# A change to a kernel

A Trainium2 kernel in raw Bass. Each change is traced through the code before it is run; then its result is given, and at the end why.

## The inputs

From the reference program:

~~~python
D_MODEL = 1024
BATCH = 1
SEQ = 512
DEPTH = 2
MEM_LEN = 256
EPS = 1e-6
SSM_HEADS = 16
SSM_HEAD_DIM = 64
D_SSM = SSM_HEADS * SSM_HEAD_DIM
SSM_GROUPS = 4
SSM_STATE = 128
SSM_CONV = 4
SSM_CHUNK = 128
CONV_CH = D_SSM + 2 * SSM_GROUPS * SSM_STATE
MLA_HEADS = 16
QK_NOPE = 64
QK_ROPE = 32
V_DIM = 64
Q_LORA = 384
KV_LORA = 256
D_ATTN = MLA_HEADS * V_DIM
ROPE_THETA = 10000.0
Q_BLOCK = 128
D_MIX = D_SSM + D_ATTN
_O1 = D_SSM
_O2 = _O1 + CONV_CH
_O3 = _O2 + SSM_HEADS
_O4 = _O3 + Q_LORA
_O5 = _O4 + KV_LORA
D_IN = _O5 + QK_ROPE
IN_SPLITS = (_O1, _O2, _O3, _O4, _O5)
MEM_HEADS = 4
MEM_HEAD_DIM = D_MODEL // MEM_HEADS
D_FF = 2816
FFN_CONV = 3
CTX_LEN = 256
GRID_W = 64
N_MIXERS = 3
HEAD_DIM = 64
N_HEADS = D_MODEL // HEAD_DIM
N_KV_HEADS = max(1, N_HEADS // 4)
NA_WIN_H = 8
NA_WIN_W = 16
NA_QCOLS = 16
NA_KCOLS = NA_QCOLS + NA_WIN_W
SWA_RADIUS = 128
D_FF_2 = ((8 * D_MODEL // 3 + 127) // 128) * 128
CONV_W = 3
RMS_EPS = 1e-6
NEG_INF = -1e30
def setup_inputs(seed=0):
    out = dict(first_inputs(seed))
    for name, value in second_inputs(seed + 1).items():
        if name != "x":
            out[name + "_2"] = value
    return out
def setup_inputs(seed=0):
    import zlib
    import numpy as np
    out = dict(_drawn_inputs(seed))
    spreads = {}
    factors = {'ssm_norm': 3.758,
     'q_norm': 4.401,
     'attn_out_norm': 3.351,
     'norm_mem_q': 8.0,
     'norm_mem_kv': 8.0,
     'norm_ffn': 3.464,
     'ffn_conv_b': 3.363,
     'g_attn_2': 8.0,
     'g_ffn_2': 6.501,
     'na_g_q_2': 8.0,
     'na_g_k_2': 8.0,
     'na_rpb_2': 6.698,
     'swa_g_q_2': 8.0,
     'swa_g_k_2': 8.0,
     'swa_sink_2': 8.0,
     'ffn_conv_b_2': 6.983}
    for name, (base, spread) in spreads.items():
        noise = np.random.default_rng([zlib.crc32(name.encode()), seed]).standard_normal(out[name].shape)
        drawn = base * np.exp(spread * noise) if base else spread * noise
        out[name] = jnp.asarray(drawn.astype(out[name].dtype))
    for name, factor in factors.items():
        out[name] = (out[name] * factor).astype(out[name].dtype)
    return out
~~~

## The kernel

This version passes the check below. Parts that the changes do not touch are left out, as marked.

~~~python
from contextlib import ExitStack
import numpy as np
import concourse.bass as bass
from concourse import mybir
F32 = mybir.dt.float32
F32R = mybir.dt.float32r
I32 = mybir.dt.int32
ALU = mybir.AluOpType
ACT = mybir.ActivationFunctionType
AX = mybir.AxisListType
P = 128
SEQ, CTX, DM = 512, 256, 1024
LAYERS = 2
KD = DM // P
QB = SEQ // P
EPS = 1e-6
SSM_HEADS, SSM_DIM, GROUPS, STATE = 16, 64, 4, 128
PER_GROUP = SSM_HEADS // GROUPS
XBC = (SSM_HEADS * SSM_DIM + 2 * GROUPS * STATE) // P
TAPS = 4
NOPE, ROPE, VD = 64, 32, 64
QL, KVL = 384 // P, 256 // P
MLA_HEADS, PAIRS = 16, 8
MEM = 256
MEM_HEADS = 4
FF = 2816 // P
FTAPS = 3
HEADS, HD, KV_HEADS = 16, 64, 4
# ... lines 29 to 69 left out
    at, tile, split, chunk = {}, 0, 0, 0
# ... lines 71 to 79 left out
    at, n = {}, 0
    def add(name, k):
        nonlocal n
        at[name] = n
# ... lines 84 to 100 left out
def build(nc, a_stream, a_x, a_mem, a_ctx, a_pos, a_cols, a_const, a_bias, a_mod, a_out):
    L, n_tiles = place_linears()
    COL, n_cols = columns()
    with ExitStack() as stack:
# ... lines 105 to 127 left out
        arena = sb("arena", [P, ARENA])
# ... lines 129 to 154 left out
        ps = stack.enter_context(nc.psum_tensor("ps", [P, 8, 512], F32))
        psf = ps[:, :, :].rearrange("p b n -> p (b n)")
        def cut(at, *shape, of=arena):
            n = int(np.prod(shape))
            assert at + n <= ARENA
            v = of[:, at:at + n]
            return v if len(shape) == 1 else v.rearrange(
                "p (" + " ".join("abc"[:len(shape)]) + ") -> p " + " ".join("abc"[:len(shape)]),
                **{k: s for k, s in zip("abc", shape)})
        def cut_parts(at, *shape):
            return cut(at, *shape, of=arena_parts)
        def K(name):
            return const[:, CONST_AT[name]:CONST_AT[name] + P]
        def col(key, i=0):
            return cols[:, bass.ds(COL[key] + i, 1)] if not isinstance(i, int) else cols[:, COL[key] + i:COL[key] + i + 1]
        ident, ones = K("ident"), K("ones")
        xbc = cut(0, XBC, SEQ)
        z = cut(8192, KD, SEQ)
        w_high, w_rest = cut_parts(18432, 2, TILE), cut_parts(20480, 2, TILE)
        small = cut(12288, SMALL, SEQ)
        qT = cut(15872, 4, SEQ)
        kT = cut(17920, 4, SEQ)
# ... lines 177 to 185 stand in the diff
            return spare[k // 4][0:16, k % 4, :]
        cbm = spare[0]
        btok = hc[:, 0:6, :].rearrange("p a b -> p (a b)").rearrange("p (g c n) -> p g c n", g=GROUPS, c=3)
        ecs, mdec = sq, conv
        cs_h = [prob[:, 0, 0:512], prob[:, 1, 0:512], probT[:, 0, 0:512], probT[:, 1, 0:512]]
        mod_tile = [spare[0][:, 0:2, :], spare[0][:, 2:4, :], sq[:, 0:2, :], sq[:, 2:4, :]]
        mod_acc = [ps[:, 5 + v, :] for v in range(2)]
        mod_whole = [spare[1][:, v, :] for v in range(2)]
        m_in = cut(14336, KD, MEM)
        m_h, m_rest = cut_parts(16384, KD, MEM), cut_parts(12288, KD, MEM)
        m_q = cut(4096, KD, SEQ)
        m_k = cut(8192, KD, MEM)
        m_v = cut(10240, 2, DM)
        glu = cut(0, FF, SEQ)
# ... lines 200 to 212 left out
        q2 = cut(0, KD, SEQ)
        k2 = cut(4096, KD, SEQ + CTX)
        v2 = cut(10240, 6, DM)
        v2_swa = cut(7168, 6, KV_HEADS * HD)
        qc2 = cut(16384, KD, CTX)
        v2_shifted = nc.alloc_sbuf_tensor_at("v2_shifted", [P, 3, DM], F32, offset=place["rstd"])
        na_prob = [quarters[:, 2 * s:2 * s + 2, :].rearrange("p a b -> p (a b)") for s in range(2)]
        na_probT = [cut(20480 + 1024 * s, 1024) for s in range(2)]
        swa_prob = [cut(8704 + 1024 * s, 1024) for s in range(2)]
        swa_probT = [cut(11264 + 1024 * s, 1024) for s in range(3)]
        bias_of = [t[:, :, :].rearrange("p a b -> p (a b)").rearrange("p (a b k) -> p a b k", a=2, b=QB) for t in (sq, conv)]
        S = {}
        for name in ("mem_in", "pos_in", "cols_in", "const_in", "tables_in", "ctx_in", "stored", "tile_used", "lin_free",
                     "sq_ready", "sq_added", "norm_mm", "mixed", "squared_gain", "final_done", "turned_sum", "spread", "var_ready", "std_ready", "newton", "rstd_ready", "normed", "modded",
                     "conv_base", "conv_tap", "xbc_ready", "silu_ready", "glu_ready",
                     "h_half", "h_ready", "raw_half", "raw_used", "tile_half", "half_ready", "rest_ready", "gh_ready", "g_ready", "ang", "trig", "rope_done", "kpe_mul", "kpe_ready", "q_proj", "q_evac", "k_evac", "v_evac", "o_evac",
# ... lines 229 to 238 stand in the diff
        mod_landed = [sem(f"mod_landed{i}") for i in range(MOD_TILES)]
        x_in = [sem(f"x_in{k}") for k in range(KD)]
        def wait(eng, name, value):
            if not isinstance(value, int) or value > 0:
                eng.wait_ge(S[name] if isinstance(name, str) else name, value)
        def repeat(eng, count, body, tail=False, head=1):
            for i in range(head if count > 2 else 1):
                body(i)
            if count == 2:
# ... lines 248 to 291 left out
        def pre_high_act(act, pre, ready, chunks):
            for k in chunks:
                for name, value in ready(k):
                    wait(act, name, value)
                act.activation(pre.high[k], x[:, k, :], ACT.Identity, scale=pre.gain_of(k)).then_inc(S["pre_high"], 1)
        def pre_rest_dve(dve, pre, chunks):
            for k in chunks:
                dve.wait_ge(S["pre_high"], pre.at + k + 1)
                dve.scalar_tensor_tensor(out=pre.rest[k], in0=x[:, k, :], scalar=pre.gain_of(k), in1=pre.high[k].bitcast(F32),
                                         op0=ALU.mult, op1=ALU.subtract).then_inc(S["pre_rest"], 1)
        def pre_scale_dve(dve, pre, lin, nm, to, name):
            dve.tensor_copy(rstd[:, :], nm.rows()).then_inc(S["pre_rows"], 1)
            dve.wait_ge(S["pre_rows"], pre.at // KD + 1)
# ... lines 305 to 307 left out
        def squares_act(act, nm, src, ready, chunks=None, before={}):
            for k in chunks or range(nm.n):
                if k in before:
                    before[k]()
                if k == 0:
                    wait(act, "norm_mm", nm.mm0)
                for name, value in ready(k):
                    wait(act, name, value)
                if k >= 4 and nm.adds:
                    act.wait_ge(S["sq_added"], nm.add0 + max(1, k - 4))
                elif k >= 4:
                    act.wait_ge(S["norm_mm"], nm.mm0 + k - 3)
                act.activation(sq[:, k % 4, :nm.w], src(k), ACT.Square).then_inc(S["sq_ready"], 1)
        def squares_pool(pool, nm, chunks=None):
# ... lines 322 to 329 left out
        def norm_pe(pe, nm, only=None):
            wait(pe, "std_ready", nm.i)
            wait(pe, "var_ready", nm.exact0)
            parts = [(std[:, :nm.w], "sq_added", nm.add0 + nm.adds)] if nm.adds else []
            parts += [(sq[:, k % 4, :nm.w], "sq_ready", nm.sq0 + k + 1) for k in range(nm.adds + bool(nm.adds), nm.n)]
            for n, (part, name, value) in enumerate(parts):
                if only and n not in only:
                    continue
                pe.wait_ge(S[name], value)
                if nm.turned is None:
                    mm = pe.matmul(ps[:, nm.bank, :nm.w], ones, part, start=n == 0, stop=n == len(parts) - 1)
                else:
                    c = nm.columns
                    weights = ones[:, 0:1] if c == 1 else pair_of_ones[:, n, :]
                    for t in range(nm.w // P):
                        at = (n * 4 + t) * c
                        mm = pe.matmul(ps[:, nm.bank, at:at + c], part[:, t * P:(t + 1) * P], weights, start=True, stop=True)
                mm.then_inc(S["norm_mm"], 1)
            assert len(parts) == nm.sums
# ... lines 349 to 360 left out
        def root_act(act, nm):
# ... lines 362 to 367 left out
            act.activation(root, total, ACT.Sqrt, bias=col("eps"), scale=1.0 / nm.features).then_inc(S["std_ready"], 1)
# ... lines 369 to 399 left out
        def scale_dve(dve, nm, src, gain_of, dst, chunks=None, ready=lambda k: ()):
            for k in chunks or range(nm.n):
                for name, value in ready(k):
                    wait(dve, name, value)
                dve.scalar_tensor_tensor(out=dst(k), in0=src(k), scalar=gain_of(k), in1=nm.rows(), op0=ALU.mult,
                                         op1=ALU.mult).then_inc(S["normed" if nm.counted else "final_done"], 1)
# ... lines 406 to 410 left out
        def split_dve(dve, nm, src, gain_of, high, rest, shift=None, moved=None, chunks=None, before=None, inverse=True):
# ... lines 412 to 414 left out
            def scale(k):
# ... lines 416 to 418 left out
            def leave(k):
                dve.wait_ge(S["half_ready"], nm.half0 + k + 1)
                to, top = rest(k), high(k).bitcast(F32)
                if moved:
                    ins = dve.tensor_tensor(to, moved(k), top, ALU.subtract)
                elif shift:
                    ins = dve.scalar_tensor_tensor(out=to, in0=slot(nm, k), scalar=shift(k), in1=top, op0=ALU.add,
                                                   op1=ALU.subtract)
                else:
                    ins = dve.tensor_tensor(to, slot(nm, k), top, ALU.subtract)
                ins.then_inc(S["rest_ready"], 1)
# ... lines 430 to 437 left out
        def high_act(act, nm, high, shift=None, moved=None, chunks=None):
            for k in chunks or range(nm.n):
                act.wait_ge(S["normed"], nm.normed0 + k + 1)
                to, of_ = high(k), slot(nm, k)
                if moved:
                    wait(act, "rest_ready", nm.half0 + k - 3)
                    act.activation(by_columns(moved(k), False), by_columns(of_, True), ACT.Identity, bias=shift(k))
                    act.activation(by_columns(to, False), by_columns(of_, True), ACT.Identity, bias=shift(k)).then_inc(S["half_ready"], 1)
                elif shift:
                    act.activation(to, of_, ACT.Identity, bias=shift(k)).then_inc(S["half_ready"], 1)
# ... lines 448 to 535 left out
                            pe.wait_ge(S["raw_used"], lin.tile0 + m + 1)
# ... lines 537 to 557 left out
                    pe.wait_ge(S["raw_used"], lin.tile0 + m + 1)
# ... lines 559 to 624 left out
        def linear_each(eng, lin, op, half=None, tail=False, head=1, ahead=0):
# ... lines 626 to 656 left out
                        pe.wait_ge(S["raw_used"], lin.tile0 + t + 1)
# ... lines 658 to 698 left out
        def heads_of(a):
            return slice(a * HD, (a + 1) * HD)
        def att_pe(pe, A, p, half, par, first, last, fill={}):
# ... lines 702 to 751 left out
        def att_dve(dve, A, p, half, par, first, last, then={}):
# ... lines 753 to 781 left out
        def att_act(act, A, p, half, par, first, last, then={}):
# ... lines 783 to 837 left out
        lat_high, lat_rest = lat_spaces[:QL + KVL], lat_spaces[QL + KVL:]
        mw_space = hc_parts[:, 0:6, :].rearrange("p a b -> p (a b)")
        SECTIONS = [(0, QL * P), (QL * P, 2 * QL * P), (2 * QL * P, (2 * QL + KVL) * P)]
        mw_high = [mw_space[:, 0:QL * P], mw_space[:, 2 * QL * P:3 * QL * P], rstd_parts[:, 0:KVL * P]]
        mw_rest = [mw_space[:, QL * P:2 * QL * P], mw_space[:, 3 * QL * P:4 * QL * P], rstd_parts[:, KVL * P:2 * KVL * P]]
# ... lines 843 to 865 left out
                pool.tensor_tensor(mw_rest[section], ring[:, t % RING, slice(*SECTIONS[section])], mw_high[section].bitcast(F32), ALU.subtract)                    .then_inc(S["raw_used" if section == 2 else "mw_rest"], 1)
        def mla_units(l):
            return [MlaUnit(l, p, n) for p in range(PAIRS) for n in range(MLA_UNITS)]
        def mla_project(pe, l, p, par):
# ... lines 870 to 890 left out
            def keys():
                pe.wait_ge(S["q_evac"], 2 * i + 1)
                if p >= FIRST_SPLIT:
                    pe.wait_ge(S["raw_used"], lin.tile0 + 2 * p + 1)
# ... lines 895 to 897 left out
                    mm.then_inc(S["k_proj"], 1)
# ... lines 899 to 913 left out
        def mla_pe(pe, l):
            units = mla_units(l)
            first = U_MLA[l]
            pe.wait_ge(S["normed"], N[l]["kv"].done)
# ... lines 918 to 1013 left out
        def mla_act(act, l):
            units = mla_units(l)
            lin = L["mla", l]
            def evac_k(p):
                par = p % 2
                if p >= FIRST_SPLIT:
                    act.wait_ge(S["k_proj"], l * (PAIRS - FIRST_SPLIT) + p - FIRST_SPLIT + 1)
                else:
                    act.wait_ge(S["raw_used"], lin.tile0 + p * 2 + 1)
# ... lines 1023 to 1026 left out
                act.wait_ge(S["raw_used"], lin.tile0 + p * 2 + 2)
# ... lines 1028 to 1031 left out
            def exps(un):
# ... lines 1033 to 1035 left out
                act.activation(un.prob, un.scores, ACT.Exp, bias=nmax[:, un.c], accum_out=psum_of[:, un.c]).then_inc(S["p_done"], 1)
# ... lines 1037 to 1058 left out
        def mla_squares_pool(pool, nm, l):
# ... lines 1060 to 1069 left out
            for k in range(QL + KVL):
                pool.wait_ge(S["lat_high"], l * (QL + KVL) + k + 1)
                pool.tensor_tensor(lat_rest[k], small[:, k, :], lat_high[k].bitcast(F32), ALU.subtract).then_inc(S["lat_rest"], 1)
# ... lines 1073 to 1079 left out
        def rope_dve(dve):
# ... lines 1081 to 1085 left out
            def chain(ins):
                step[0] += 1
                ins.then_inc(S["ang"], 1)
# ... lines 1089 to 1118 left out
        def dt_act(act, l):
            a0, d0 = 9 * l, 15 * l
            def exponent():
# ... lines 1122 to 1126 left out
                act.activation(row_of(2), row_of(1), ACT.Exp, scale=-1.0).then_inc(S["dt_a"], 1)
                act.activation(decay_a[:, :], cols[r16, COL["a_log", l]:COL["a_log", l] + 1], ACT.Exp).then_inc(S["dt_a"], 1)
# ... lines 1129 to 1131 left out
            def ends():
                act.wait_ge(S["dt_d"], d0 + 14)
                for c in range(QB):
                    end = c * P + P - 1
                    act.activation(row_of(1)[:, c * P:(c + 1) * P], row_of(7)[:, c * P:(c + 1) * P], ACT.Exp, scale=-1.0,
                                   bias=row_of(7)[:, end:end + 1]).then_inc(S["dt_a"], 1)
            return exponent, log, ends
        def dt_dve(dve, l):
# ... lines 1140 to 1156 left out
            for c in range(QB):
                cc = slice(c * P, (c + 1) * P)
                after(10, lambda: dve.tensor_tensor_scan(row_of(7)[:, cc], ones[r16, :], row_of(2)[:, cc], 0.0, ALU.mult, ALU.add))
            dve.wait_ge(S["tcol"], l + 1)
            dve.tensor_copy(tcols[:, :, :], ps[:, 4, 0:192].rearrange("p (k n) -> p k n", k=3)).then_inc(S["dt_d"], 1)
        def dt_pe(pe, l):
            pe.wait_ge(S["dt_a"], 9 * (l + 1))
            for kind, row in enumerate((0, 7, 1)):
                for c in range(QB):
                    at = (kind * QB + c) * 16
                    mm = pe.transpose(ps[:, 4, at:at + 16], row_of(row)[:, c * P:(c + 1) * P], ident[r16, 0:16])
            mm.then_inc(S["tcol"], 1)
        def tcol(kind, c, h0, hn):
            return tcols[:, kind, :].rearrange("p (c h) -> p c h", h=16)[:, c, h0:h0 + hn]
        CC = slice(0, QB)
        def ssd_pe(pe, l):
            pe.wait_ge(S["xbc_ready"], XBC * (l + 1))
            for j in range(KD):
                if j >= 2:
                    pe.wait_ge(S["xd_evac"], l * KD + j - 1)
                for c in range(QB):
                    mm = pe.transpose(ps[:, j % 2, c * P:(c + 1) * P], xbc[:, j, c * P:(c + 1) * P], ident)
                mm.then_inc(S["xs_t"], 1)
            pe.wait_ge(S["o_evac"], MLA_HEADS * (l + 1))
            for g in range(GROUPS):
                if g >= 2:
                    pe.wait_ge(S["b_evac"], l * GROUPS + g - 1)
                for c in range(QB - 1):
                    mm = pe.transpose(ps[:, 2 + g % 2, c * P:(c + 1) * P], xbc[:, KD + g, c * P:(c + 1) * P], ident)
                mm.then_inc(S["b_t"], 1)
            for g in range(GROUPS):
                if g >= 2:
                    pe.wait_ge(S["cb_evac"], l * GROUPS + g - 1)
                for c in range(QB):
# ... lines 1191 to 1201 stand in the diff
                        pe.wait_ge(S["t_ready"], at)
# ... lines 1203 to 1235 stand in the diff
                act.activation(btok[:, g, :, :], ps[:, 2 + g % 2, 0:384].rearrange("p (c n) -> p c n", c=3), ACT.Copy)\
                   .then_inc(S["b_evac"], 1)
            root_act(act, N[l]["attn"])
            for g in range(GROUPS):
                at = l * SSM_HEADS + g * PER_GROUP
                if g > 0:
                    act.wait_ge(S["prev_step"], 5 * (l * GROUPS + g))
                for r in range(PER_GROUP):
# ... lines 1244 to 1258 stand in the diff
            attention_highs(act, l, GROUPS - 1)
        def attention_highs(act, l, g):
            for k in (2 * g, 2 * g + 1):
# ... lines 1262 to 1267 stand in the diff
            dve.wait_ge(S["dt_d"], 15 * (l + 1))
            for j in range(KD):
                dve.wait_ge(S["xs_t"], l * KD + j + 1)
                dve.tensor_tensor(xd[:, :, j * P:(j + 1) * P].rearrange("p c (h d) -> p c h d", h=2),
                                  ps[:, j % 2, :].rearrange("p (c h d) -> p c h d", c=QB, h=2),
                                  tcol(0, CC, 2 * j, 2).unsqueeze(3).to_broadcast([P, QB, 2, 64]), ALU.mult).then_inc(S["xd_evac"], 1)
            for g in range(GROUPS):
                dve.wait_ge(S["cb_done"], l * GROUPS + g + 1)
                dve.tensor_tensor(cbm[:, g, :].rearrange("p (c n) -> p c n", c=QB), ps[:, 4 + g % 2, :].rearrange("p (c n) -> p c n", c=QB),
                                  K("lower").unsqueeze(1).to_broadcast([P, QB, P]), ALU.mult).then_inc(S["cb_evac"], 1)
            for g in range(GROUPS):
# ... lines 1279 to 1316 stand in the diff
                for c in range(QB - 1):
                    ins = pool.tensor_tensor(xd2[:, c, :].rearrange("p (h d) -> p h d", h=4),
# ... lines 1319 to 1329 stand in the diff
                    act.wait_ge(S["xbc_ready"], l * XBC + i * 4 + (j - 3))
                act.activation(conv[:, j, :], ps[:, j, :], ACT.Identity, bias=col(("conv_b", l), m),
                               scale=col(("conv_w", l), m + (TAPS - 1) * XBC)).then_inc(S["conv_base"], 1)
                act.wait_ge(S["lin_free"], L["xbc", l].chunk0 + m + 1)
                act.activation(xbc[:, m, :], conv[:, j, :], ACT.Silu).then_inc(S["xbc_ready"], 1)
            linear_each(act, L["xbc", l], op, high)
        CB_FIRST = [l * (XBC + 2 * FF) for l in range(LAYERS)]
        CB_UP = [CB_FIRST[l] + XBC for l in range(LAYERS)]
# ... lines 1338 to 1340 left out
        at = 0
        for l in range(LAYERS):
            TAPS_AT["xbc", l] = at
# ... lines 1344 to 1349 left out
        def taps_dve(dve, lin, base0, taps0, width, taps, then=None, half=None, head=1):
            inner = len(taps) - 1
            def op(i, j, m):
                dve.wait_ge(S["conv_base"], base0 + m + 1)
                for n, (w, shift) in enumerate(taps):
                    if n:
                        dve.wait_ge(S["conv_tap"], taps0 + m * inner + n)
                    if shift > 0:
                        to, of = conv[:, j, shift:width], ps[:, j, 0:width - shift]
                    else:
                        to, of = conv[:, j, 0:width + shift], ps[:, j, -shift:width]
                    dve.scalar_tensor_tensor(out=to, in0=of, scalar=w(m), in1=to, op0=ALU.mult, op1=ALU.add)\
# ... lines 1362 to 1366 left out
        def up_act(act, lin, key_w, key_b, base_tap, pair0, width, down, then=None, head=1, pre=None):
            def op(i, j, m):
                if pre and isinstance(i, int) and i == 0 and j < 2:
                    act.wait_ge(S["pre_scaled"], pre.scaled + j + 1)
                if not (isinstance(i, int) and i == 0):
                    act.wait_ge(S["glu_ready"], pair0 + i * 2 + (j // 2 - 1))
                act.activation(conv[:, j, :width], ps[:, j, :width], ACT.Identity, bias=col(key_b, m),
                               scale=col(key_w, m + base_tap * 2 * FF)).then_inc(S["conv_base"], 1)
# ... lines 1375 to 1403 left out
        D_AT, at = {}, 0
# ... lines 1405 to 1420 left out
                        pe.wait_ge(S["raw_used"], lin.tile0 + n + 1)
# ... lines 1422 to 1457 left out
        def down_dve(dve, key, to, width, gate=None, then={}, split=False):
            lin = L[key]
            def add(half):
                for m in range(4 * half, 4 * half + 4):
                    if gate is None:
                        ins = dve.tensor_tensor(to[:, m, :], to[:, m, :], ps[:, m, :width], ALU.add)
                    else:
                        ins = dve.scalar_tensor_tensor(out=to[:, m, :], in0=ps[:, m, :width], scalar=gate(m), in1=to[:, m, :],
                                                       op0=ALU.mult, op1=ALU.add)
                    ins.then_inc(S["lin_free"], 1)
# ... lines 1468 to 1490 left out
        def residual_dve(dve, lin, to, width, gate=None, then=None, half=None):
            def op(i, j, m):
                if gate is None:
                    ins = dve.tensor_tensor(to[:, m, :], to[:, m, :], ps[:, j, :width], ALU.add)
                else:
                    ins = dve.scalar_tensor_tensor(out=to[:, m, :], in0=ps[:, j, :width], scalar=gate(m), in1=to[:, m, :],
                                                   op0=ALU.mult, op1=ALU.add)
                ins.then_inc(S["lin_free"], 1)
# ... lines 1499 to 1505 left out
        def mod_load(act, l, g, j):
            at = group_at(l, g)
            wait(act, "mod_step", at * STEPS + 4 * (j + 1) - STEPS)
            src = a_mod[l, g, j] if isinstance(g, int) else a_mod[l, bass.ds(g, 1), j].rearrange("g p n -> (g p) n")
            act.dma_start(mod_tile[j].rearrange("p a b -> p (a b)"), src).then_inc(mod_landed[j], 16)
        def mod_tile_dve(dve, l, g, j):
            at = group_at(l, g)
            dve.wait_ge(mod_landed[j], at * 16 + 16)
            for kk in range(2):
                for v in range(2):
                    n, k = 4 * j + 2 * kk + v, 2 * j + kk
                    part, last = mod_tile[j][:, kk, :], n >= STEPS - 2
                    wait(dve, "mod_step", at * STEPS + (n - 1))
                    if last:
                        wait(dve, "mod_summed", at)
                    if n < 2:
                        dve.tensor_scalar(mod_acc[v], part, cond[:, k, v:v + 1], None, ALU.mult).then_inc(S["mod_step"], 1)
                    else:
                        dve.scalar_tensor_tensor(out=mod_whole[v] if last else mod_acc[v], in0=part, scalar=cond[:, k, v:v + 1],
                                                 in1=mod_acc[v], op0=ALU.mult, op1=ALU.add).then_inc(S["mod_step"], 1)
        def mod_sum_pe(pe, l, g):
            at = group_at(l, g)
            pe.wait_ge(S["mod_step"], at * STEPS + STEPS)
# ... lines 1529 to 1532 left out
            mm.then_inc(S["mod_summed"], 1)
        def mod_add_dve(dve, l, g):
            at = group_at(l, g)
            dve.wait_ge(S["mod_summed"], at + 1)
            if isinstance(g, int):
                to, bias = mod[:, l, 4 * g:4 * g + 4, :], cols[:, COL["b_mod", l] + 4 * g:COL["b_mod", l] + 4 * g + 4]
            else:
                to, bias = mod[:, l, bass.ds(g * 4, 4), :], cols[:, bass.ds(g * 4 + COL["b_mod", l], 4)]
# ... lines 1541 to 1579 left out
        def copy_act(act, lin, to, width, func=ACT.Copy, scale=1.0, then={}, skip=0):
            def op(i, j, m):
                if skip and isinstance(m, int) and m < skip:
                    return
                if skip and isinstance(m, int) and m == skip:
                    act.wait_ge(S["lin_free"], lin.chunk0 + skip)
                act.activation(to(m), ps[:, j, :width], func, scale=scale).then_inc(S["lin_free"], 1)
# ... lines 1587 to 1632 left out
        def mem_pass(l):
            def units(p, half, par):
                out = []
                for hd in range(MEM_HEADS):
                    for b in range(QB):
                        qs = slice(b * P, (b + 1) * P)
                        out.append(dict(
# ... lines 1640 to 1642 left out
                            out=[(ps[:, 2 * (hd % 2) + c, qs],
                                  lambda kb, hd=hd, c=c: m_v[:, kb, hd * 256 + c * P:hd * 256 + (c + 1) * P]) for c in range(2)]))
# ... lines 1645 to 1661 left out
        N = []
        for l in range(LAYERS):
            N.append(dict(mix=Norm(KD, SEQ, DM, True, bank=5, tail=4 if l else 0, turned=4), q=Norm(QL, SEQ, QL * P, True, halves=False),
                          kv=Norm(KVL, SEQ, KVL * P, True, bank=5, halves=False),
                          attn=Norm(KD, SEQ, DM, True, bank=6, pooled=True, halves=False), ssm=Norm(KD, SEQ, DM, True, tail=0, turned=5),
# ... lines 1667 to 1680 left out
        QK_AT, at = {}, 0
# ... lines 1682 to 1697 left out
        def qk_act(act, key, width, scaled):
            q0 = QK_AT[key]
            scale, bias = (1.0, "hd_eps") if scaled else (1.0 / HD, "eps")
# ... lines 1701 to 1725 left out
        class Duo:
# ... lines 1727 to 1742 left out
            def cut(self, tiles, n):
                un = self.units[n]
                return tiles[n % len(tiles)][:, 0:un.step * len(un.heads)].rearrange("p (a k) -> p a k", a=len(un.heads))[:, :, 0:un.w]
# ... lines 1746 to 1753 left out
        def duo_pe(pe, D):
# ... lines 1755 to 1789 left out
            N = len(D.units)
# ... lines 1791 to 1804 left out
        def duo_exps_act(act, D, n):
# ... lines 1806 to 1809 left out
            for i, a in enumerate(un.heads):
                ins = act.activation(D.cut(D.prob, n)[:, i, :], D.scores(n)[:, i, :], ACT.Exp, bias=top2[:, un.block % 2, a:a + 1],
# ... lines 1812 to 1850 left out
        NA = Duo(U_NA, INV_NA, na_blocks(), na_prob, na_probT, "na_evac", [("lin_free", L["v", 0].chunk0 + 1)],
# ... lines 1852 to 1868 left out
        def na_dve(dve):
# ... lines 1870 to 1886 left out
            N = len(NA.units)
# ... lines 1888 to 1899 left out
        def na_act(act):
# ... lines 1901 to 1904 left out
            N = len(NA.units)
# ... lines 1906 to 1956 left out
        SWA = Duo(U_SWA, INV_SWA, swa_blocks(), swa_prob, swa_probT, "swa_evac",
# ... lines 1958 to 1961 left out
        def swa_dve(dve):
# ... lines 1963 to 1990 left out
            N, per = len(SWA.units), len(SWA.units) // PAIRS
# ... lines 1992 to 2001 left out
        def swa_act(act):
            def high_of_pair(p):
                o_high_act(act, O_SWA + p, "swa_evac", (p + 1) * SWA_UNITS, o_high[:, p, :], h[:, p, :])
            N, per = len(SWA.units), len(SWA.units) // PAIRS
            for n in range(N + 1):
                if n < N:
                    un = SWA.units[n]
                    duo_exps_act(act, SWA, n)
                    for a in un.heads:
                        ins = act.activation(esink[:, un.block % 2, a:a + 1], cols[:, COL["sink"] + 2 * un.of.p + a:COL["sink"] + 2 * un.of.p + a + 1],
# ... lines 2012 to 2020 left out
        def of(t, w=None):
            return (lambda k: t[:, k, :]) if w is None else (lambda k: t[:, k, 0:w])
# ... lines 2023 to 2179 left out
        def _(dve):
            for l in range(LAYERS):
# ... lines 2182 to 2192 left out
                taps_dve(dve, L["xbc", l], CB_FIRST[l], TAPS_AT["xbc", l], SEQ, conv_taps(l))
# ... lines 2194 to 2208 left out
                if l == 0:
                    dve.wait_ge(S["cond_ready"], 1)
# ... lines 2211 to 2229 left out
            dve.tensor_scalar(nsink[:, :], cols[:, COL["sink"]:COL["sink"] + HEADS], -1.0, None, ALU.mult).then_inc(S["nsink_ready"], 1)
            for l in range(LAYERS):
                n = N2[l]
                if l == 0:
                    def end(k):
# ... lines 2235 to 2271 left out
        def _(act):
# ... lines 2273 to 2276 left out
            act.dma_start(posi[:, :], a_pos.to_broadcast([P, SEQ])).then_inc(S["pos_in"], 16)
            def down_squares(nm, src, lin, at=12):
                return {at + k: lambda k=k: squares_act(act, nm, src, freed(lin), [k]) for k in range(4)}
            for l in range(LAYERS):
                n = N[l]
                if l == 0:
                    act.wait_ge(S["const_in"], 16)
                    act.activation(root_t[:, 0:1], ones[:, 0:1], ACT.Sqrt)
                    squares_act(act, n["mix"], X, lambda k: [(x_in[k], 16)])
                    first_high(act, L["small", l])
                    act.wait_ge(S["cols_in"], 16)
                else:
                    squares_act(act, n["mix"], X, freed(L["down", l - 1]), range(4, KD))
# ... lines 2290 to 2297 left out
                else:
                    copy_act(act, L["small", l], lambda m: small[:, m, :], SEQ, skip=2)
                xbc_act(act, l)
                def latent_q():
                    squares_act(act, n["q"], of(small), lambda k: ())
                def latent_kv():
                    root_act(act, n["q"])
                    squares_act(act, n["kv"], lambda k: small[:, QL + k, :], lambda k: ())
                exponent, log, ends = dt_act(act, l)
                copy_act(act, L["z", l], lambda m: z[:, m, :], SEQ, ACT.Silu,
# ... lines 2308 to 2314 stand in the diff
                    return lambda: squares_act(act, n["mkv"], of(m_in), lambda k: [("mem_in", 16 * (l + 1))], chunks)
                def residuals(*chunks):
                    return lambda: squares_act(act, n["mq"], X, freed(L["out", l]), chunks)
                def both(*work):
                    return lambda: [w() for w in work]
                def scan(*chunks):
                    return lambda: high_act(act, n["ssm"], of(z_high), chunks=chunks)
                highs(act, L["out", l], {
                    1: both(lambda: root_act(act, n["ssm"]), scan(0, 1, 2)), 2: scan(3, 4, 5), 3: scan(6, 7), 4: memory(*range(KD)),
# ... lines 2324 to 2335 left out
                def outputs(k):
                    squares_act(act, n["ffn"], X, freed(L["mo", l]), [k])
                    pre_high_act(act, PRE["up", l], freed(L["mo", l]), [k])
                highs(act, L["mo", l], {k: lambda k=k: outputs(k) for k in range(KD)})
# ... lines 2340 to 2500 left out
    half, rot = ROPE // 2, np.r_[ROPE // 2:ROPE, 0:ROPE // 2]
# ... lines 2502 to 2508 left out
        for at in (64, 96):
# ... lines 2510 to 2512 left out
        put(("xbc", l), tiles_of(w[:, o[0]:o[1]]))
# ... lines 2514 to 2556 left out
    at, n = columns()
# ... lines 2558 to 2601 left out
    half = HD // 2
# ... lines 2603 to 2613 left out
def pack_bias(rpb):
    t = np.arange(SEQ)
    row, col = by_columns(t)
# ... lines 2617 to 2650 left out
~~~

## The check

Each version is built for the chip and then run in the instruction-level simulator with its race detector on. The run must end, and the outputs must be finite and agree with the reference within bounds. A version can fail by a data race, a semaphore race, a deadlock, NaN or inf, wrong values, a read of memory that it has not written, or a refusal by the build. The simulator fills memory that was never written with NaN and refuses most reads of bytes that still belong to an earlier tile.

## Change 1, to the kernel above

~~~diff
--- before.py
+++ after.py
@@ -177,9 +177,9 @@
         vT = cut(19968, 2 * QB, V1)
         dt_raw = small[:, QL + KVL, :]
         xd = cut(12288, QB, 1024)
-        prevs = cut(16384, 3, 256)
+        prevs_of = [cut(20480, 3, 256), cut(16384, 3, 256)]
+        skip = cut(21248, 2, P)
         xd2 = cut(17152, 3, 256)
-        ytmp = cut(17920, SEQ)
         tcols = cut(22528, 3, 4 * 16)
         spare = [t[:, :, :].rearrange("p a b -> p (a b)").rearrange("p (g n) -> p g n", n=SEQ) for t in (ctx, hc)]
         def row_of(k):
@@ -229,10 +229,10 @@
                      "mla_inv", "mla_pn", "sc_done", "biased", "max_raw", "nm_ready", "p_done", "ri_ready", "pn_done", "pt_done",
                      "pt_ready", "pv_done", "dt_a", "dt_d", "tcol", "xs_t", "xd_evac", "xd2_ready", "b_t", "b_evac", "cb_done",
                      "cb_evac", "csb_done", "ecs_ready", "t_ready", "e_ready", "m_ready", "st_done", "prev_step",
-                     "cs_ready", "y_done", "y_evac", "yz_ready", "cond_ready", "mod_step", "mod_summed",
+                     "cs_ready", "y_done", "y_evac", "cond_ready", "mod_step", "mod_summed",
                      "mod_ready", "gain_ready", "qsq_ready", "qsq_mm", "qstd_ready", "qrstd_ready", "rot_mm",
                      "rot_cos", "rot_sin", "roped", "shifted", "inv_spread", "inv_row", "sink_exp", "sum_ready", "mo_evac", "na_evac", "swa_evac", "o_high", "o_rest", "mo_high",
-                     "k_proj", "lat_high", "lat_rest", "mw_high", "mw_rest", "pre_high", "pre_rest", "pre_rows", "pre_scaled", "nsink_ready"):
+                     "k_proj", "lat_high", "lat_rest", "mw_high", "mw_rest", "pre_high", "pre_rest", "pre_rows", "pre_scaled", "skip_ready", "nsink_ready"):
             S[name] = sem(name)
         landed = [sem(f"landed{i}") for i in range(RING)]
         bias_in = [sem(f"bias_in{i}") for i in range(2)]
@@ -1191,11 +1191,8 @@
                     cc = slice(c * P, (c + 1) * P)
                     mm = pe.matmul(ps[:, 4 + g % 2, cc], xbc[:, KD + g, cc], xbc[:, KD + GROUPS + g, cc], start=True, stop=True)
                 mm.then_inc(S["cb_done"], 1)
-            def decays(g):
-                if g == 0:
-                    pe.wait_ge(S["xd_evac"], KD * (l + 1))
-                    pe.wait_ge(S["b_evac"], GROUPS * (l + 1))
-                for r in range(PER_GROUP):
+            def decays(g, heads):
+                for r in heads:
                     if g > 0:
                         at = l * SSM_HEADS + (g - 1) * PER_GROUP + r + 1
                         pe.wait_ge(S["ecs_ready"], at)
@@ -1203,33 +1200,46 @@
                     hd = g * PER_GROUP + r
                     pe.matmul(ps[:, r, :], ident[r16, hd:hd + 1].to_broadcast([16, P]), row_of(7), start=True,
                               stop=True).then_inc(S["csb_done"], 1)
-            norm_pe(pe, N[l]["attn"])
-            decays(0)
-            for g in range(GROUPS):
-                pe.wait_ge(S["cb_evac"], GROUPS * (l + 1))
+            def states(g):
                 pe.wait_ge(S["xd2_ready"], l * GROUPS + g + 1)
                 if g > 0:
                     pe.wait_ge(S["prev_step"], 5 * (l * GROUPS + g))
                 for c in range(QB - 1):
                     mm = pe.matmul(ps[:, 4 + c // 2, c % 2 * 256:c % 2 * 256 + 256], btok[:, g, c, :], xd2[:, c, :], start=True, stop=True)
                 mm.then_inc(S["st_done"], 1)
+            def outputs(g, q):
+                prevs, j = prevs_of[g % 2], 2 * g + q
+                heads = [(half, 2 * q + half, g * PER_GROUP + 2 * q + half) for half in range(2)]
+                if g > 0:
+                    pe.wait_ge(S["y_evac"], l * KD + j - 1)
+                pe.wait_ge(S["skip_ready"], l * KD + j + 1)
+                for half in range(2):
+                    pe.matmul(ps[heads_of(half), 6 + q, :], skip[:, q, half * 64:half * 64 + 64], xbc[:, j, :], start=True, stop=False)
+                pe.wait_ge(S["prev_step"], 5 * (l * GROUPS + g + 1))
+                pe.wait_ge(S["m_ready"], l * SSM_HEADS + heads[1][2] + 1)
+                pe.wait_ge(S["cs_ready"], l * SSM_HEADS + heads[1][2] + 1)
+                for c in range(QB):
+                    cc = slice(c * P, (c + 1) * P)
+                    for half, r, hd in heads:
+                        mm = pe.matmul(ps[heads_of(half), 6 + q, cc], xd[:, c, hd * 64:hd * 64 + 64], mdec[:, r, cc], start=False, stop=False)
+                    for half, r, hd in heads if c else ():
+                        mm = pe.matmul(ps[heads_of(half), 6 + q, cc], prevs[:, c - 1, r * 64:r * 64 + 64], cs_h[r][:, cc],
+                                       start=False, stop=c == QB - 1)
+                mm.then_inc(S["y_done"], 1)
+            norm_pe(pe, N[l]["attn"])
+            pe.wait_ge(S["xd_evac"], KD * (l + 1))
+            pe.wait_ge(S["b_evac"], GROUPS * (l + 1))
+            decays(0, range(PER_GROUP))
+            pe.wait_ge(S["cb_evac"], GROUPS * (l + 1))
+            states(0)
+            for g in range(GROUPS):
                 if g + 1 < GROUPS:
-                    decays(g + 1)
-                pe.wait_ge(S["prev_step"], 5 * (l * GROUPS + g + 1))
-                for q in range(2):
-                    heads = [(half, 2 * q + half, g * PER_GROUP + 2 * q + half) for half in range(2)]
-                    pe.wait_ge(S["m_ready"], l * SSM_HEADS + heads[1][2] + 1)
-                    pe.wait_ge(S["cs_ready"], l * SSM_HEADS + heads[1][2] + 1)
-                    if g > 0:
-                        pe.wait_ge(S["y_evac"], l * KD + 2 * (g - 1) + q + 1)
-                    for c in range(QB):
-                        cc = slice(c * P, (c + 1) * P)
-                        for half, r, hd in heads:
-                            mm = pe.matmul(ps[heads_of(half), 6 + q, cc], xd[:, c, hd * 64:hd * 64 + 64], mdec[:, r, cc], start=True, stop=c == 0)
-                        for half, r, hd in heads if c else ():
-                            mm = pe.matmul(ps[heads_of(half), 6 + q, cc], prevs[:, c - 1, r * 64:r * 64 + 64], cs_h[r][:, cc],
-                                           start=False, stop=True)
-                    mm.then_inc(S["y_done"], 1)
+                    decays(g + 1, (0, 1))
+                outputs(g, 0)
+                if g + 1 < GROUPS:
+                    decays(g + 1, (2, 3))
+                    states(g + 1)
+                outputs(g, 1)
         def ssd_act(act, l):
             for g in range(GROUPS):
                 act.wait_ge(S["b_t"], l * GROUPS + g + 1)
@@ -1244,15 +1254,18 @@
                     act.wait_ge(S["csb_done"], at + r + 1)
                     if g > 0:
                         act.wait_ge(S["cs_ready"], at - PER_GROUP + r + 1)
-                        act.wait_ge(S["y_done"], l * KD + 2 * (g - 1) + r // 2 + 1)
                     act.activation(ecs[:, r, :], ps[:, r, :], ACT.Exp).then_inc(S["ecs_ready"], 1)
-                    for c in range(QB):
-                        cc = slice(c * P, (c + 1) * P)
-                        ins = act.activation(mdec[:, r, cc], ps[:, r, cc], ACT.Relu, bias=tcol(1, c, g * PER_GROUP + r, 1), scale=-1.0)
-                    ins.then_inc(S["t_ready"], 1)
-                for r in range(PER_GROUP):
-                    act.wait_ge(S["t_ready"], at + r + 1)
-                    act.activation(mdec[:, r, :], mdec[:, r, :], ACT.Exp, scale=-1.0).then_inc(S["e_ready"], 1)
+                for q in range(2):
+                    if g > 0:
+                        act.wait_ge(S["y_done"], l * KD + 2 * (g - 1) + q + 1)
+                    for r in (2 * q, 2 * q + 1):
+                        for c in range(QB):
+                            cc = slice(c * P, (c + 1) * P)
+                            ins = act.activation(mdec[:, r, cc], ps[:, r, cc], ACT.Relu, bias=tcol(1, c, g * PER_GROUP + r, 1), scale=-1.0)
+                        ins.then_inc(S["t_ready"], 1)
+                    for r in (2 * q, 2 * q + 1):
+                        act.wait_ge(S["t_ready"], at + r + 1)
+                        act.activation(mdec[:, r, :], mdec[:, r, :], ACT.Exp, scale=-1.0).then_inc(S["e_ready"], 1)
                 if g > 0:
                     attention_highs(act, l, g - 1)
             first_high(act, L["out", l])
@@ -1262,6 +1275,19 @@
                 act.wait_ge(S["y_evac"], l * KD + k + 1)
                 o_high_act(act, O_OUT[l] + k, "normed", N[l]["attn"].normed0 + k + 1, o_high[:, k, :], h[:, k, :])
         def ssd_dve(dve, l):
+            def previous(g):
+                at, p0, prevs = l * SSM_HEADS + g * PER_GROUP, 5 * (l * GROUPS + g), prevs_of[g % 2]
+                dve.wait_ge(S["st_done"], l * GROUPS + g + 1)
+                dve.wait_ge(S["ecs_ready"], at + PER_GROUP)
+                dve.tensor_copy(prevs[:, 0, :], ps[:, 4, 0:256]).then_inc(S["prev_step"], 1)
+                for c in (1, 2):
+                    dve.wait_ge(S["prev_step"], p0 + 2 * c - 1)
+                    end = c * P + P - 1
+                    dve.tensor_tensor(prevs[:, c, :].rearrange("p (r d) -> p r d", r=4), prevs[:, c - 1, :].rearrange("p (r d) -> p r d", r=4),
+                                      ecs[:, :, end:end + 1].to_broadcast([P, 4, 64]), ALU.mult).then_inc(S["prev_step"], 1)
+                    dve.wait_ge(S["prev_step"], p0 + 2 * c)
+                    dve.tensor_tensor(prevs[:, c, :], prevs[:, c, :], ps[:, 4 + c // 2, c % 2 * 256:c % 2 * 256 + 256], ALU.add)\
+                       .then_inc(S["prev_step"], 1)
             def rests_of(*chunks):
                 for k in chunks:
                     o_rest_dve(dve, O_OUT[l] + k, o_high[:, k, :], h_parts[:, k, :], h[:, k, :])
@@ -1279,38 +1305,29 @@
                 at = l * SSM_HEADS + g * PER_GROUP
                 if g == 0:
                     inverse_dve(dve, N[l]["attn"])
-                p0 = 5 * (l * GROUPS + g)
-                dve.wait_ge(S["st_done"], l * GROUPS + g + 1)
-                dve.wait_ge(S["ecs_ready"], at + PER_GROUP)
-                dve.tensor_copy(prevs[:, 0, :], ps[:, 4, 0:256]).then_inc(S["prev_step"], 1)
-                for c in (1, 2):
-                    dve.wait_ge(S["prev_step"], p0 + 2 * c - 1)
-                    end = c * P + P - 1
-                    dve.tensor_tensor(prevs[:, c, :].rearrange("p (r d) -> p r d", r=4), prevs[:, c - 1, :].rearrange("p (r d) -> p r d", r=4),
-                                      ecs[:, :, end:end + 1].to_broadcast([P, 4, 64]), ALU.mult).then_inc(S["prev_step"], 1)
-                    dve.wait_ge(S["prev_step"], p0 + 2 * c)
-                    dve.tensor_tensor(prevs[:, c, :], prevs[:, c, :], ps[:, 4 + c // 2, c % 2 * 256:c % 2 * 256 + 256], ALU.add)\
-                       .then_inc(S["prev_step"], 1)
-                for r in range(PER_GROUP):
-                    dve.wait_ge(S["e_ready"], at + r + 1)
-                    dve.tensor_tensor(mdec[:, r, :], mdec[:, r, :], cbm[:, g, :], ALU.mult).then_inc(S["m_ready"], 1)
-                scale_dve(dve, N[l]["attn"], of(h), lambda k: col(("attn_norm", l), k), of(h), chunks=(2 * g, 2 * g + 1))
+                if g == 0:
+                    previous(0)
+                for q in range(2):
+                    for r in (2 * q, 2 * q + 1):
+                        dve.wait_ge(S["e_ready"], at + r + 1)
+                        dve.tensor_tensor(mdec[:, r, :], mdec[:, r, :], cbm[:, g, :], ALU.mult).then_inc(S["m_ready"], 1)
+                    j = 2 * g + q
+                    if j >= 2:
+                        dve.wait_ge(S["y_done"], l * KD + j - 1)
+                    dve.tensor_scalar(skip[:, q, :], ident, col(("dskip", l), j), None, ALU.mult).then_inc(S["skip_ready"], 1)
+                    scale_dve(dve, N[l]["attn"], of(h), lambda k: col(("attn_norm", l), k), of(h), chunks=(j,))
                 if g > 0:
                     rests_of(2 * g - 2, 2 * g - 1)
                 for q in range(2):
                     j = 2 * g + q
-                    dve.wait_ge(S["y_done"], l * KD + j + 1)
-                    if j:
-                        dve.wait_ge(S["yz_ready"], l * KD + j)
-                    dve.scalar_tensor_tensor(out=ytmp, in0=xbc[:, j, :], scalar=col(("dskip", l), j), in1=ps[:, 6 + q, :],
-                                             op0=ALU.mult, op1=ALU.add).then_inc(S["y_evac"], 1)
-                    dve.wait_ge(S["y_evac"], l * KD + j + 1)
+                    if q and g + 1 < GROUPS:
+                        previous(g + 1)
                     if j == KD - 1:
                         rests_of(KD - 2, KD - 1)
-                    dve.tensor_tensor(z[:, j, :], z[:, j, :], ytmp, ALU.mult).then_inc(S["yz_ready"], 1)
+                    dve.wait_ge(S["y_done"], l * KD + j + 1)
+                    dve.tensor_tensor(z[:, j, :], z[:, j, :], ps[:, 6 + q, :], ALU.mult).then_inc(S["y_evac"], 1)
         def ssd_pool(pool, l):
-            for g in range(GROUPS):
-                at = l * SSM_HEADS + g * PER_GROUP
+            def weighted(g):
                 pool.wait_ge(S["xd_evac"], l * KD + 2 * g + 2)
                 if g > 0:
                     pool.wait_ge(S["st_done"], l * GROUPS + g)
@@ -1319,11 +1336,16 @@
                                              xd[:, c, g * 256:(g + 1) * 256].rearrange("p (h d) -> p h d", h=4),
                                              tcol(2, c, 4 * g, 4).unsqueeze(2).to_broadcast([P, 4, 64]), ALU.mult)
                 ins.then_inc(S["xd2_ready"], 1)
-                if g > 0:
-                    pool.wait_ge(S["y_done"], l * KD + 2 * g)
+            weighted(0)
+            for g in range(GROUPS):
+                at = l * SSM_HEADS + g * PER_GROUP
                 for r in range(PER_GROUP):
+                    if g > 0:
+                        pool.wait_ge(S["y_done"], l * KD + 2 * (g - 1) + r // 2 + 1)
                     pool.wait_ge(S["ecs_ready"], at + r + 1)
                     pool.tensor_tensor(cs_h[r], xbc[:, KD + GROUPS + g, :], ecs[:, r, :], ALU.mult).then_inc(S["cs_ready"], 1)
+                    if r == 1 and g + 1 < GROUPS:
+                        weighted(g + 1)
         def xbc_act(act, l):
             def op(i, j, m):
                 if not (isinstance(i, int) and i == 0):
@@ -2308,7 +2330,7 @@
                          then={0: latent_q, 1: latent_kv, 2: lambda: root_act(act, n["kv"]), 3: exponent, 4: log, 6: ends})
                 mla_act(act, l)
                 ssd_act(act, l)
-                squares_act(act, n["ssm"], of(z), lambda k: [("yz_ready", l * KD + k + 1), ("cs_ready", (l + 1) * SSM_HEADS),
+                squares_act(act, n["ssm"], of(z), lambda k: [("y_evac", l * KD + k + 1), ("cs_ready", (l + 1) * SSM_HEADS),
                                                              ("prev_step", 5 * (l + 1) * GROUPS)])
                 act.dma_start(m_in[:, :, :], a_mem).then_inc(S["mem_in"], 16)
                 def memory(*chunks):
~~~

### Trace

1. The diff in order.
 - Layout: `prevs` becomes `prevs_of` at arena 20480..21248 and 16384..17152. `skip` is 21248..21504 and `ytmp` goes.
 - Semaphores: `yz_ready` goes and `skip_ready` comes.
 - `ssd_pe`: `decays` is split by heads. `states` (banks 4, 5) runs a group ahead. `outputs` (banks 6, 7) adds a skip matmul.
 - `ssd_act`: the `y_done` wait moves from `ecs` to the `mdec` writes, by pair.
 - `attention_highs`: shown as context only, with its `y_evac` wait.
 - `ssd_dve`: `previous` is a function. There is a `skip` write per j, and one multiply from PSUM increments `y_evac`.
 - `ssd_pool`: `weighted(g+1)` moves after r == 1, and `cs_h` waits are per pair.
 - `squares_act` of `z` waits on `y_evac`.

2. Skip matmul arithmetic. `skip[:, q, :]` is `ident` times `col(("dskip", l), j)`, per partition. With lhsT columns half*64..+64 and rhs `xbc[:, j, :]`, output row half*64+m equals dskip times `xbc` at that row, which is the old `in0 * scalar` term. The value is right.

3. Accumulation flags. The skip matmul has start=True over 64 partitions and all 512 columns: quadrants 0,1 for half 0, quadrants 2,3 for half 1. The Trainium skill's PSUM page says such a matmul clears the bits of the bank in the quadrants written and sets those of its columns, and later ones without it add. The two halves do not share quadrants, so nothing clears a partial sum. Stop is true only at c == 3, and the same page says the last flag has no effect. Closed.

4. Does bank 6 still hold the attention norm's sum when `outputs(0, 0)` writes it? `norm_pe` puts it in bank 6 and `root_act` reads it. The skip matmul waits for `skip_ready` 1, issued on DVE after `inverse_dve`, `previous(0)` and m of heads 0,1. Those m need `e_ready`, which ACT gives after `root_act` in its strict FIFO. The ACT read is therefore ordered; the body of `inverse_dve` is left out.

5. Buffers over groups, l=0. `previous(1)` writes the 16384 copy. `previous(2)`, issued in DVE's g=1, writes the 20480 copy, whose readers `outputs(0, *)` ended at `y_done` 2, awaited at g=0, q=1. `previous(3)` follows `y_done` 4 from g=1 likewise. `skip[0]` at j=2 waits `y_done` 1, and `skip[1]` at j=7 waits `y_done` 6, the finish of j=5. Each is covered.

6. `ecs` lost its `y_done` wait. Its readers are Pool (`cs_ready`, still awaited by head) and DVE's decay factor (`prev_step` 5*(l*4+g), awaited before the heads). `mdec` pair q is read by `outputs(g-1, q)`, and `y_done` 2*(g-1)+q+1 is awaited before its Relu. `cs_h` on Pool has the same value by r//2. No reader is missed.

7. `states(g+1)` overwrites banks 4 and 5 after `prev_step` 5*(g+1), when `previous(g)` has finished reading. `xd2` is rewritten after `st_done` g+1. Both are covered.

8. Waits at g=0. PE does `decays(0)`, `states(0)`, `decays(1,(0,1))`, which needs `ecs_ready` and `t_ready` up to 2. `outputs(0,0)` needs `skip_ready` 1, `prev_step` 5, `m_ready` 2 and `cs_ready` 2, all available. Then `decays(1,(2,3))`, `states(1)` (`xd2_ready` 2, from Pool after r=1 with `st_done` 1), and `outputs(0,1)`. DVE takes `y_done` 1, issues `y_evac` 1, runs `previous(1)` once `st_done` is 2 and `ecs_ready` is 8, takes `y_done` 2 and issues `y_evac` 2. ACT in g=1 reaches `ecs_ready` 8 without waiting for `y_evac`. It moves.

9. Middle trip, g=1. After its skips DVE calls `rests_of(0, 1)`. The highs come from ACT's `attention_highs(act, l, 0)`, which waits `y_evac` 1 and 2, both already issued. At g=3, `rests_of(4, 5)` needs `y_evac` 5 and 6, issued in g=2. These pass.

10. Last trip, g=3, q=1, j=7. Is the final `rests_of` still behind the count its highs need? The old order was:
 - `scalar_tensor_tensor(out=ytmp, ...)` with `.then_inc(S["y_evac"], 1)`, giving 8;
 - wait for `y_evac` 8;
 - `rests_of(KD - 2, KD - 1)`;
 - the `z` multiply.
 The new order is `if j == KD - 1: rests_of(KD - 2, KD - 1)`, then `dve.wait_ge(S["y_done"], l * KD + j + 1)`, then the `z` multiply with `.then_inc(S["y_evac"], 1)`. On entering `rests_of(6, 7)` at l=0 only j=0..6 have been issued, so `y_evac` can reach 7 and no more.

11. ACT's side. `attention_highs(act, l, GROUPS - 1)` runs k = 6 and 7 with `act.wait_ge(S["y_evac"], l * KD + k + 1)`. For k=6 the value 7 is met and the high of chunk 6 is made. For k=7 the value is 8, so ACT stops before `o_high_act(... o_high[:, 7, :], h[:, 7, :])`.

12. DVE's side. `rests_of` calls `o_rest_dve(dve, O_OUT[l] + k, o_high[:, k, :], h_parts[:, k, :], h[:, k, :])`. It takes the high of chunk 7 as input, and its index is the one passed to `o_high_act`, with semaphores `o_high` and `o_rest` listed. Its body is left out. The operands require a wait for high 7, since the producer is another engine. That high needs `y_evac` 8, which only the DVE multiply behind this rest can give. The circle is DVE rest 7, ACT high 7, `y_evac` 8, DVE. PE, Pool and later `squares_act` give no `y_evac`, so nothing breaks it.

13. One other place: `skip` at 21248..21504 lies within `w_rest`, which starts at 20480. A split of one of the first `out` tiles into it before `y_done` 8 would collide with the last skips. The engine and waits of that split are left out, so this remains only possible.

14. Weighing: the circle at j=7 in layer 0 holds on every schedule. The `w_rest` overlap depends on unseen lines. Arithmetic, flags and the other handovers come out covered. The forecast is a hang at the end of the first layer's scan, with DVE and ACT waiting on each other.

Verdict before the run: it deadlocks (chance of passing: 4 in 100).

### Result

The version failed with a data race.

~~~text
RaceCondition: Single-core race (core 0)
WRITE(arena_parts_54) without proper synchronization with prior op READ(arena) which is PE instruction #1579, but this WRITE is only synchronized with PE instructions through #1578.
Prior Instruction I-2045 :  PE Matmult wait:S[skip_ready]>=7 out=[dt.float32@ps_set+3072:[[4096, 64], [1, 512]]] in=[dt.float32@arena_set+3072:[[23040, 128], [1, 512]], dt.float32@arena_set+21248:[[23040, 128], [1, 64]]] start_tensor_calc=True stop_tensor_calc=False tile_size=(128, 64) tile_position=(0, 0) 
Current Instruction I-31244 :  PL TensorTensor wait:S[raw_used]>=48 out=[dt.float32r@arena_parts_54_set+20992:[[23040, 128], [1, 512]]] in=[dt.float32@ring_set+512:[[4096, 128], [1, 512]], dt.float32@arena_parts_54_set+18944:[[23040, 128], [1, 512]]] op=AluOpType.subtract  update:S[raw_used]++1
~~~

## Trying a fix

Step 13 found it: Pool's subtract writes 20992..21504, over `skip[:, 0, :]` at 21248, read by PE #1579 (j=6); `y_done` 6 covers only #1578. `ytmp`'s old 17920 lies outside `w_rest`. Steps 10 to 12 likely name a hidden hang; the rests must follow the last multiply.

~~~diff
--- before.py
+++ after.py
@@ -179,5 +179,5 @@
         xd = cut(12288, QB, 1024)
         prevs_of = [cut(20480, 3, 256), cut(16384, 3, 256)]
-        skip = cut(21248, 2, P)
+        skip = cut(17920, 2, P)
         xd2 = cut(17152, 3, 256)
         tcols = cut(22528, 3, 4 * 16)
@@ -1323,8 +1323,8 @@
                     if q and g + 1 < GROUPS:
                         previous(g + 1)
+                    dve.wait_ge(S["y_done"], l * KD + j + 1)
+                    dve.tensor_tensor(z[:, j, :], z[:, j, :], ps[:, 6 + q, :], ALU.mult).then_inc(S["y_evac"], 1)
                     if j == KD - 1:
                         rests_of(KD - 2, KD - 1)
-                    dve.wait_ge(S["y_done"], l * KD + j + 1)
-                    dve.tensor_tensor(z[:, j, :], z[:, j, :], ps[:, 6 + q, :], ALU.mult).then_inc(S["y_evac"], 1)
         def ssd_pool(pool, l):
             def weighted(g):
~~~

`skip` takes 17920..18176, between the end of `xd2` and `w_high`. Its first write follows `st_done` 1, hence the attention reads of `kT`; `m_h` comes after `y_evac` 8. `prevs_of[0]` stays under `w_rest`, but Pool has awaited `y_done` 6, its last reader. The last multiply now gives `y_evac` 8 before DVE needs high 7. Left-out users of 17920 or of banks 6 and 7 remain the risk, a modest one. Chance of passing: 86 in 100.

The patched version passed the check.

The run confirms that with `skip` at 17920 and the last rests behind the last multiply the check passes; the patched version was not run on a chip. The move cures the reported race, adds no wait and keeps every part of the change. The first hunk was not run alone, so the hang is not proven; the second puts the final rests behind PE's last outputs again, as they were before the change. That `m_h` comes after `y_evac` 8 rests on left-out lines.

## Why change 1 failed

The message gives the rule that decides the case: a write must be ordered after a prior read of the same bytes. Before the change no scan buffer whose place is printed lay in `w_rest`: `prevs` and `ytmp` both ended below `w_high`, so the split of `out` needed no wait on the scan's readers.

A chip could be harmed, since the Trainium skill's overview says that engines synchronise only through semaphores: PE could read weights as `skip`, or DVE's later `skip` write could corrupt `w_rest` (not run).

The trace in hindsight. Step 13 found the overlap but called it only possible, and step 14 ranked the hang first. Step 5, "Each is covered", tested `skip` only against the scan's own accesses, not against `w_rest`.

The ranking in step 14 overlooked the order in `ssd_act`: `first_high(act, L["out", l])` stands before `attention_highs(act, l, GROUPS - 1)`. In ACT's order the high of tile 1 therefore does not stand behind the waits for `y_evac` 7 and 8, and a hang on chunk 7 would not hold it back. The printed waits ahead of it reach `y_done` 6 at most, while `skip` is read up to `y_done` 8. The new tenant thus outlives the point where the split may start.

The circle of step 12 is likely real, though the body of `o_rest_dve` is unseen and no run showed it; the patched version does not have it.

To carry over. When a scratch buffer moves onto a weight-staging area, compare its last read or write with the earliest point at which the next linear's split can begin, using the semaphore values that the splitting engine has awaited, itself or through the engines it waited for. Before ranking a hang first, check whether the conflicting write is issued ahead of it.
